# A change to a kernel

A Trainium2 kernel in raw Bass. Each change is traced through the code before it is run; then its result is given, and at the end why.

## The inputs

From the reference program:

~~~python
D_MODEL = 1024
BATCH = 1
SEQ = 512
DEPTH = 1
DEC_BATCH = 8
DEC_SEQ = 1
PAST_LEN = 1024
PAGE_SIZE = 128
D_RNN = D_MODEL
LRU_BLOCKS = 16
LRU_BW = D_RNN // LRU_BLOCKS
CONV_W = 4
LRU_C = 8.0
N_HEADS = 8
HEAD_DIM = 64
N_KV = 2
GROUP = N_HEADS // N_KV
D_Q = N_HEADS * HEAD_DIM
D_KV = N_KV * HEAD_DIM
ROPE_DIM = HEAD_DIM // 4
ROPE_THETA = 500000.0
CMP_LEN = 32
CMP_STRIDE = 16
CMP_HID = 256
SLC_BLOCK = 64
N_SEL = 16
WINDOW = 512
Q_BLOCK = 64
N_EXPERTS = 32
TOP_K = 4
D_FF = D_MODEL
SWIGLU_LIMIT = 7.0
SWIGLU_ALPHA = 1.702
EPS = 1e-6
NEG = -1e30
BIG = 1e30
kernel_name = 'hawk_nsa_moe_step'
~~~

The reference program's inputs, by name, type and shape:

~~~text
x_prompt: float32 [1, 512, 1024]
x_sample: float32 [8, 1, 1024]
page_table: int32 [8, 8]
cache_k_cmp: float32 [1, 80, 128, 2, 64]
cache_v_cmp: float32 [1, 80, 128, 2, 64]
cache_k_slc: float32 [1, 80, 128, 2, 64]
cache_v_slc: float32 [1, 80, 128, 2, 64]
cache_k_win: float32 [1, 8, 512, 2, 64]
cache_v_win: float32 [1, 8, 512, 2, 64]
state_h: float32 [1, 8, 1024]
state_conv: float32 [1, 8, 3, 1024]
g_mix: float32 [1, 1024]
w_in: float32 [1, 1024, 5400]
conv_w: float32 [1, 4, 1024]
conv_b: float32 [1, 1024]
lru_wa: float32 [1, 16, 64, 64]
lru_ba: float32 [1, 16, 64]
lru_wx: float32 [1, 16, 64, 64]
lru_bx: float32 [1, 16, 64]
lru_lambda: float32 [1, 1024]
g_q: float32 [1, 64]
g_k_cmp: float32 [1, 64]
g_k_slc: float32 [1, 64]
g_k_win: float32 [1, 64]
cmp_pos_k: float32 [1, 32, 64]
cmp_w1_k: float32 [1, 32, 64, 256]
cmp_w2_k: float32 [1, 256, 64]
cmp_pos_v: float32 [1, 32, 64]
cmp_w1_v: float32 [1, 32, 64, 256]
cmp_w2_v: float32 [1, 256, 64]
w_proj_a: float32 [1, 1024, 1024]
w_proj_b: float32 [1, 512, 1024]
w_out: float32 [1, 1024, 1024]
g_ffn: float32 [1, 1024]
router_w: float32 [1, 1024, 32]
router_b: float32 [1, 32]
exp_w_up: float32 [1, 32, 1024, 2048]
exp_b_up: float32 [1, 32, 2048]
exp_w_down: float32 [1, 32, 1024, 1024]
exp_b_down: float32 [1, 32, 1024]
~~~

## The kernel

This version passes the check below. Parts that the changes do not touch are left out, as marked.

~~~python
from contextlib import ExitStack
import math
import numpy as np
import concourse.bass as bass
from concourse import mybir
ALU = mybir.AluOpType
ACT = mybir.ActivationFunctionType
AX = mybir.AxisListType.X
F32 = mybir.dt.float32
I32 = mybir.dt.int32
U32 = mybir.dt.uint32
F32R = mybir.dt.float32r
P = 128
D = 1024
KD = D // P
NPR = 512
NSA = 8
NT = NPR + NSA
HN = NT // 2
QT_N = NPR // P
TT = QT_N + 1
PAST = 1024
PAGE = 128
NPG = PAST // PAGE
NPAGES = NSA * NPG
HD = 64
NKV = 2
NG = 4
NH = NKV * NG
NROW = NSA * NH
NHN = NH + 3 * NKV
QC = NH * HD
KVC = 6 * NKV * HD
TC = QC + KVC + 3 * NH
LP = 8
NCH = 32
CHS = PAST // 16
CF = 256
WIN = 512
NE = 32
TOPK = 4
RT = 5
RN = NT // RT
SLOTS = 5 * P
TRASH = NT
SCALE = HD ** -0.5
NEG = -1e30
EPS = 1e-6
LIMIT = 7.0
ALPHA = 1.702
SLOT = 4096
NSLOT = 6
ROUTER_IN = 80
VC = 3 * NKV * HD
class Steps:
    def __init__(self, eng, own):
        self.eng, self.own, self.n, self.last = eng, own, {}, None
    def __call__(self, ins, sem=None):
        sem = self.own if sem is None else sem
        self.n[id(sem)] = self.n.get(id(sem), 0) + 1
        ins.then_inc(sem, 1)
        self.last = (sem, self.n[id(sem)])
    def settle(self):
        self.eng.wait_ge(*self.last)
def ring_plan():
    return [("ar0", 1), ("ag0", 1), ("ar1", 1), ("ag1", 1),
            ("xsk", 2), ("w1k", 1), ("xsv", 2), ("w1v", 1),
            ("kslc", 2), ("vslc", 2), ("kwin", 1), ("vwin", 1),
            ("ga0", 1), ("gb0", 1), ("pa0", 1), ("pb0", 1),
            ("ga1", 1), ("gb1", 1), ("pa1", 1), ("pb1", 1),
            ("wo0", 1), ("wo1", 1)]
def build(nc, d):
    ctx = ExitStack()
    with ctx:
        def sb(name, shape, dt=F32):
            return ctx.enter_context(nc.sbuf_tensor(name, shape, dt))
        def sem(name):
            return ctx.enter_context(nc.semaphore(name))
        def both(name, cols):
            with nc.sbuf_tensor(name, [P, cols], F32) as plain:
                pass
            return plain, ctx.enter_context(nc.sbuf_tensor(name + "_rounded", [P, cols], F32R))
        ring, ring_r = both("ring", NSLOT * SLOT)
        slab, slab_r = both("slab", KD * TC)
# ... lines 85 to 93 left out
        ident = sb("ident", [P, P])
        SMALL = 1670
        small = sb("small", [P, SMALL])
        bank = ctx.enter_context(nc.psum_tensor("bank", [P, 8, 512], F32))
        at = [0]
        def part(n):
            at[0] += n
            assert at[0] <= SMALL
            return small[:, at[0] - n:at[0]]
# ... lines 103 to 129 left out
        ovf = part(2)
# ... lines 131 to 142 left out
        NFRONT = j
        eslot = [(NFRONT + c) % NSLOT for c in range(6)]
        ebase = [16 * loads[s] for s in eslot]
        def chunk(name, n=1):
            s = slot_of[name]
            return ring[:, s * SLOT:(s + n) * SLOT]
        def w8(name):
            return chunk(name).rearrange("p (k n) -> p k n", k=KD)
# ... lines 151 to 153 left out
        A = slab[:, 0:4 * NT].rearrange("p (m t) -> p m t", m=4)
        V = slab[:, 4 * NT:8 * NT].rearrange("p (m t) -> p m t", m=4)
        IX = slab[:, 8 * NT:12 * NT].rearrange("p (m t) -> p m t", m=4)
        Y = slab[:, 12 * NT:20 * NT].rearrange("p (m t) -> p m t", m=KD)
# ... lines 158 to 163 left out
        PR = slab[:, 0:2048].rearrange("p (b h k) -> p b h k", b=2, h=2)
        PT = slab[:, 2048:4096].rearrange("p (b h k) -> p b h k", b=2, h=2)
# ... lines 166 to 180 left out
        OA = [x.rearrange("p (g v e) -> p g v e", g=NG, v=NKV) for x in (qf[:, 576:1088], slab[:, 5120:5632])]
# ... lines 182 to 185 left out
        mb = slab[:, 5200:5200 + NT]
        sq_rows = oT_st[:, 0:D]
        xm = slab[:, 5120:5120 + 3 * D].rearrange("p (b n) -> p b n", b=3)
        tn = slab[:, 8288:8288 + 2048].rearrange("p (b n) -> p b n", b=2)
        kvf = kvraw[:, :, :].rearrange("p t c -> p (t c)")
        tT = kvf[:, 0:KD * P].rearrange("p (k t) -> p k t", k=KD)
        xr = kvf[:, 1024:1024 + 2048].rearrange("p (b n) -> p b n", b=2)
        lg = kvf[:, 3072:3072 + RT * NE].rearrange("p (t e) -> p t e", t=RT)
        oh = kvf[:, 3232:3232 + 4 * NE].rearrange("p (k e) -> p k e", k=4)
        gd = kvf[:, 3360:3360 + NE]
        gdT = kvf[:, 3392:3392 + P]
        rj = kvf[:, 3520:3520 + 128]
        gffn = qf[:, 0:D]
        bdn = qf[0:NE, D:2 * D]
        rw = oT_st[:, 0:0]
        qtf = qT[:, :, :].rearrange("p g t -> p (g t)")
        rwt = qtf[:, 0:KD * NE].rearrange("p (k e) -> p k e", k=KD)
        rcon = qtf[:, 256:256 + 4 * NE + 128 + 8]
        rbias, iota_e, slot_e, tri = rcon[:, 0:32], rcon[:, 32:64], rcon[:, 64:96], rcon[:, 96:96 + RN]
        tokid = rcon[:, 200:200 + RT].bitcast(I32)
        m4 = qtf[:, 520:520 + RT * NE].rearrange("p (t e) -> p t e", t=RT)
        mx8 = qtf[:, 680:680 + RT * 8].rearrange("p (t k) -> p t k", t=RT)
        ix8 = qtf[:, 720:720 + RT * 8].rearrange("p (t k) -> p t k", t=RT)
        ixf = qtf[:, 760:760 + RT * 4].rearrange("p (t k) -> p t k", t=RT)
        gate = qtf[:, 780:780 + RT * 4].rearrange("p (t k) -> p t k", t=RT)
        rs = qtf[:, 800:832]
        posn = qtf[:, 832:832 + RT * NE].rearrange("p (t e) -> p t e", t=RT)
        dst = qtf[:, 992:992 + RT * 4].rearrange("p (t k) -> p t k", t=RT)
        dsti = qtf[:, 1012:1012 + RT * 4].rearrange("p (t k) -> p t k", t=RT)
        pairs = qtf[:, 1032:1032 + RT * 8].rearrange("p (t k x) -> p t k x", t=RT, k=4)
        ohall = xn[:, 0:2, :].rearrange("p k t -> p (k t)")[:, 0:RT * 4 * NE]\
            .rearrange("p (t k e) -> p t k e", t=RT, k=4)
        bup = oT_st[:, D:D + 512].rearrange("p (e c) -> p e c", e=NE)
        GX = [slab[:, b * D:(b + 1) * D] for b in (0, 1)]
        XT = [slab[:, (2 + b) * D:(3 + b) * D].rearrange("p (k t) -> p k t", k=KD) for b in (0, 1)]
        HH, HL = [slab_r[:, (4 + b) * D:(5 + b) * D].rearrange("p (k t) -> p k t", k=KD) for b in (0, 1)]
        HHf = slab_r[:, 4 * D:5 * D].bitcast(F32)
        YR = [slab[:, (6 + b) * D:(7 + b) * D] for b in (0, 1)]
        AA = [slab[:, 8192 + b * 512:8704 + b * 512] for b in (0, 1)]
        UU = [slab[:, 9216 + b * 512:9728 + b * 512] for b in (0, 1)]
        SG = [wide[:, SLOT + b * 512:SLOT + (b + 1) * 512] for b in (0, 1)]
        bu2 = [wide[:, SLOT + 1024 + b * 16:SLOT + 1040 + b * 16] for b in (0, 1)]
        WH = [xn_r[:, 0:SLOT], wide_r[:, 0:SLOT]]
        WHf = [w.bitcast(F32) for w in WH]
        trow = nc.dram_tensor("token_rows", (NT + P, D), F32).ap()
        table = nc.dram_tensor("slot_table", (NE * SLOTS, 2), I32).ap()
        S = {n: sem(n) for n in """
# ... lines 233 to 240 left out
            ga_done pa_done gb_done pb_done sg_ready m_ready
            wo_done router_in xm_ready ss2 rstd2 t_ready t_turned t_copied lg_done ex_in ex_done gd_ready gd_turned
            gd_copied bd_done y0_ready m4_ready pos_done ent_ready table_in scattered bup_in ovf_ready
            xg_in ent_in x_turned xt_ready ring_used up_read sig_ready h_ready hh_ready hl_ready wh_ready wl_ready y_scaled y_added
            outs_done cache_out""".split()}
        x_rows_in, t_out = ([sem(f"{n}{b}") for b in (0, 1)] for n in ("x_rows_in", "t_out"))
        y0_out = [sem(f"y0_out{b}") for b in range(3)]
        x_in, wtok_in = ([sem(f"{n}{c}") for c in range(4)] for n in ("x_in", "wtok_in"))
        ring_in = [sem(f"ring_in{i}") for i in range(NSLOT)]
# ... lines 250 to 260 left out
        def halves(pair, n=HN):
            return bank[:, 2 * pair:2 * pair + 2, 0:n]
        def expert_slot(c):
            return ring[:, eslot[c] * SLOT:(eslot[c] + 1) * SLOT]
        def expert_slot_low(c):
            return ring_r[:, eslot[c] * SLOT:(eslot[c] + 1) * SLOT]
        def split(x):
            return x.rearrange("p (h t) -> p h t", h=2)
        def fraction(k):
            return P if k < QT_N else NSA
# ... lines 271 to 277 left out
        before = {}
# ... lines 279 to 285 left out
        def some_pages(eng, dst, pool, signal, first, n):
            with eng.Fori(first // 4, (first + n) // 4) as i:
                rows = [eng.value_load(pagetab[0:1, bass.ds(4 * i + u, 1)].bitcast(I32), min_val=0, max_val=d["n_phys"] - 1)
                        for u in range(4)]
                for u, page in enumerate(rows):
                    eng.dma_start(dst[:, bass.ds((4 * i + u) * P, P)], pool[bass.ds(page * P, P), :]).then_inc(signal, 16)
        @block.sync
        def _(sp):
# ... lines 294 to 297 left out
            def slots_free(name):
                for other in dict.fromkeys(before[name]):
                    sp.wait_ge(*frees[other])
            def load(name, src):
                slots_free(name)
                sp.dma_start(chunk(name)[:, 0:src.shape[1]], src).then_inc(ring_in[slot_of[name]], 16)
            def load_pages(name, pool, signal, pages=NPAGES):
                slots_free(name)
                some_pages(sp, chunk(name, 2), pool, signal, 0, pages)
# ... lines 307 to 336 left out
            def expert_chunk(e, c):
                dst = ring[:, eslot[c] * SLOT:(eslot[c] + 1) * SLOT]
                if c < 4:
                    q = order[c]
                    src = d["w_up"][bass.ds(e * D, D), q * 512:(q + 1) * 512].rearrange("(k p) n -> p k n", p=P)
                    dst = dst.rearrange("p (k n) -> p k n", k=KD)
                else:
                    src = d["w_down"][bass.ds(e * D + (c - 4) * 512, 512), :].rearrange("(f p) n -> p f n", p=P)
                    dst = dst.rearrange("p (f n) -> p f n", f=4)
                sp.dma_start(dst, src).then_inc(ring_in[eslot[c]], 16)
# ... lines 347 to 349 left out
            with sp.Fori(1, NE) as e:
                for c in range(6):
                    sp.wait_ge(S["ring_used"], 6 * e + c - 5)
                    expert_chunk(e, c)
            sp.wait_ge(S["ovf_ready"], 1)
            most = sp.value_load(ovf[0:1, 1:2].bitcast(I32), min_val=0, max_val=NT)
            with sp.If(most > P):
# ... lines 357 to 362 left out
        def _(pe):
            mm = pe.matmul
            def two_halves(pair, lhsT, rhs, first, last):
                for h in (0, 1):
                    r = mm(bank[:, 2 * pair + h, 0:HN], lhsT, rhs[:, h * HN:(h + 1) * HN], start=first, stop=last)
                return r
# ... lines 369 to 452 left out
            def hidden_prompt(v):
                w1 = chunk(("w1k", "w1v")[v]).rearrange("p (x l f) -> p x l f", x=2, l=LP)
                pe.wait_ge(S["xp_ready"], v + 1)
                for f in range(2):
                    if v or f:
                        pe.wait_ge(S["ghp_raw"], 2 * v + f)
                    for x in range(2):
                        for l in range(LP):
                            r = mm(bank[:, 6, 66 * x:66 * x + 66], w1[:, x, l, f * P:(f + 1) * P], xp[:, v, l, :],
                                   start=l == 0, stop=l == LP - 1)
                    r.then_inc(S["cp_done"], 1)
# ... lines 464 to 559 left out
            R = slice(0, NROW)
# ... lines 561 to 624 left out
            for m in range(KD):
                c = slice((m % 4) * P, (m % 4 + 1) * P)
                for x, (name, done, ks) in enumerate((("ga", "ga_done", KD), ("pa", "pa_done", KD),
# ... lines 628 to 645 left out
                    if m == 0 and x == 0:
                        pe.wait_ge(S["smp_dve"], 7)
                        pe.transpose(bank[0:HD, 7, 0:NROW], oS[R, :], ident[R, R]).then_inc(S["smp_pe"], 1)
            def out_rows(t):
                if t >= 2:
                    pe.wait_ge(S["xm_ready"], t - 1)
                for h in range(2):
                    w = w8(f"wo{h}")
                    if t == 0:
                        pe.wait_ge(ring_in[slot_of[f"wo{h}"]], count_of[f"wo{h}"])
                    for k in range(KD):
                        r = mm(bank[0:RN, 6 * (t % 2) + h, :], mT[:, k, t * RN:(t + 1) * RN], w[:, k, :],
                               start=k == 0, stop=k == KD - 1)
                r.then_inc(S["wo_done"], 1)
            def places(t):
                pe.wait_ge(S["m4_ready"], t + 1)
                if t == RT - 1:
                    pe.wait_ge(S["ent_ready"], t)
                for u in range(t + 1):
                    lhs = tri if u == t else onesm[:, 0:RN]
                    r = mm(bank[0:RN, 5, P:P + NE], lhs[0:RN, :], m4[0:RN, u, :], start=u == 0, stop=u == t)
                if t == RT - 1:
                    for u in range(RT):
                        r = mm(bank[0:RN, 5, P + NE:P + 2 * NE], onesm[0:RN, 0:RN], m4[0:RN, u, :],
                               start=u == 0, stop=u == RT - 1)
                r.then_inc(S["pos_done"], 1)
            def turn_tile(t):
                pe.wait_ge(S["t_ready"], t + 1)
                if t >= 2:
                    pe.wait_ge(S["y0_ready"], t - 1)
                for k in range(KD):
                    r = pe.transpose(bank[:, 2 + k // 4, (k % 4) * P:(k % 4) * P + RN], tn[0:RN, t % 2, k * P:(k + 1) * P],
                                     ident[0:RN, 0:RN])
                r.then_inc(S["t_turned"], 1)
            def logits(t):
                pe.wait_ge(S["t_copied"], t + 1)
                if t >= 1:
                    pe.wait_ge(S["m4_ready"], t)
                for k in range(KD):
                    r = mm(bank[0:RN, 4, t * NE:(t + 1) * NE], tT[:, k, 0:RN], rwt[:, k, :], start=k == 0, stop=k == KD - 1)
                r.then_inc(S["lg_done"], 1)
            def turn_gates(t):
                pe.wait_ge(S["gd_ready"], t + 1)
                pe.wait_ge(S["ent_ready"], t + 1)
                if t == RT - 1:
                    pe.wait_ge(S["ovf_ready"], 1)
                pe.transpose(bank[0:NE, 5, 0:RN], gd[0:RN, :], ident[0:RN, 0:RN]).then_inc(S["gd_turned"], 1)
            def down_biases(t):
                pe.wait_ge(S["gd_copied"], t + 1)
                if t == RT - 1:
                    pe.wait_ge(S["y0_ready"], t)
                for h in range(2):
                    r = mm(bank[0:RN, 2 + h, :], gdT[0:NE, 0:RN], bdn[:, h * 512:(h + 1) * 512], start=True, stop=True)
                r.then_inc(S["bd_done"], 1)
            pe.wait_ge(S["m_ready"], KD)
            for t in range(RT + 2):
                if t < RT:
                    out_rows(t)
                if t == 1:
                    pe.wait_ge(S["router_in"], ROUTER_IN)
                if t >= 2:
                    places(t - 2)
                if 1 <= t <= RT:
                    turn_tile(t - 1)
                if 2 <= t < RT:
                    turn_gates(t - 2)
                if 1 <= t <= RT:
                    logits(t - 1)
                if t >= RT:
                    turn_gates(t - 2)
                if t >= 2:
                    down_biases(t - 2)
            def turn_rows(n, par):
                pe.wait_ge(S["xg_in"], 16 * n + 16)
                pe.wait_ge(S["xt_ready"], n + 1)
                for k in range(KD):
                    r = pe.transpose(bank[:, 6 + k // 4, (k % 4) * P:(k % 4 + 1) * P], GX[par][:, k * P:(k + 1) * P], ident[:, :])
                r.then_inc(S["x_turned"], 1)
            def block_of(n, par, following):
                for c in range(4):
                    pe.wait_ge(ring_in[eslot[c]], 16 * n + 16 + ebase[c])
                    if c == 0:
                        pe.wait_ge(S["xt_ready"], n + 2)
                    pe.wait_ge(S["up_read"], 4 * n + c + 1)
                    w = ring[:, eslot[c] * SLOT:(eslot[c] + 1) * SLOT].rearrange("p (k n) -> p k n", k=KD)
                    for f in range(4):
                        for k in range(KD):
                            r = mm(bank[:, c, f * P:(f + 1) * P], w[:, k, f * P:(f + 1) * P], XT[par][:, k, :],
                                   start=k == 0, stop=k == KD - 1)
                    r.then_inc(S["ring_used"], 1)
                for c in (4, 5):
                    pe.wait_ge(S["wl_ready"], 2 * n + c - 3)
                    pe.wait_ge(S["hl_ready"], 2 * n + c - 3)
                    if c == 4:
                        pe.wait_ge(S["y_scaled"], n + 1)
                    elif following:
                        turn_rows(n + 1, 1 - par)
                    wl = expert_slot_low(c).rearrange("p (f n) -> p f n", f=4)
                    wh = WH[c - 4].rearrange("p (f n) -> p f n", f=4)
                    for f in range(4):
                        k = 4 * (c - 4) + f
                        for h in range(2):
                            cols = slice(h * 512, (h + 1) * 512)
                            for x, (a, w) in enumerate(((HH, wh), (HH, wl), (HL, wh))):
                                r = mm(bank[:, 4 + h, :], a[:, k, :], w[:, f, cols],
                                       start=k == 0 and x == 0, stop=k == KD - 1 and x == 2)
                    r.then_inc(S["ring_used"], 1)
# ... lines 753 to 759 left out
            block_of(NE - 1, 1, False)
            pe.wait_ge(S["ovf_ready"], 1)
            most = pe.value_load(ovf[0:1, 1:2].bitcast(I32), min_val=0, max_val=NT)
            with pe.If(most > P):
                with pe.Fori(0, NE) as e:
# ... lines 765 to 768 left out
        def _(act):
# ... lines 770 to 780 left out
            def turned_queries(t):
                act.wait_ge(S["qk_turned"], t + 1)
                m = fraction(t)
                fn(qT[:, :, t * P:t * P + m], bank[:, 6, 0:NG * m].rearrange("p (g n) -> p g n", g=NG), ACT.Copy)\
                    .then_inc(S["qk_act"], 1)
            for t in range(TT):
# ... lines 787 to 790 left out
                fn(kvraw[0:m, t, 0:512], bank[0:m, b + 1, :], ACT.Copy)
                fn(kvraw[0:m, t, 512:792], bank[0:m, b + 2, 0:280], ACT.Copy).then_inc(S["tok_copied"], 1)
                act.wait_ge(S["ss_ready"], t + 1)
                fn(rsq[0:m, t, :], ssq[0:m, t, :], ACT.Sqrt, scale=1.0 / HD, bias=eps1[0:m, 0:1]).then_inc(S["rs_root"], 1)
                if t >= 1:
                    turned_queries(t - 1)
            def gates_of(m):
                j = m % 4
                act.wait_ge(S["r_done"], m + 1)
                if m >= 4:
                    act.wait_ge(S["y_ready"], j + 1)
                fn(split(A[:, j, :]), halves(2), ACT.Tanh, scale=0.5, bias=hb[:, 0, m:m + 1]).then_inc(S["th_ready"], 1)
                act.wait_ge(S["i_done"], m + 1)
                fn(split(IX[:, j, :]), halves(3), ACT.Tanh, scale=0.5, bias=hb[:, 1, m:m + 1]).then_inc(S["ti_ready"], 1)
# ... lines 805 to 818 left out
            for m in range(KD):
# ... lines 820 to 823 left out
                fn(xpp[:, m % 2, 3 + HN:3 + NPR], bank[:, 1, 0:NPR - HN], ACT.Copy)
                fn(xps[:, m, :, 3], bank[:, 1, NPR - HN:HN], ACT.Copy).then_inc(S["ar_copied"], 1)
                if m == 0:
                    turned_queries(TT - 1)
# ... lines 828 to 835 left out
            def part_copies(v):
                for u in range(4 * v, 4 * v + 4):
                    act.wait_ge(S["cs_done"], u + 1)
                    if u >= 2:
                        act.wait_ge(S["gh_raw"], u - 1)
                    else:
                        act.wait_ge(S["y_ready"], KD)
                    fn(p1c[:, u % 2, :], bank[:, 2 * (u % 3) + 1, :], ACT.Copy).then_inc(S["p1_copied"], 1)
            def prompt_parts(v):
                for f in range(2):
                    act.wait_ge(S["cp_done"], 2 * v + f + 1)
                    act.wait_ge(S["gh_raw"], 4 * v + 4)
                    if v or f:
                        act.wait_ge(S["ghp_raw"], 2 * v + f)
                    fn(p1c[:, 0, 0:66], bank[:, 6, 66:132], ACT.Copy).then_inc(S["pp_copied"], 1)
            def gelus(v):
                act.wait_ge(S["ghp_raw"], 2 * v + 2)
                for f in range(2):
                    bias = cbias[:, 2 * v + f:2 * v + f + 1]
                    fn(ghp[:, v, f, :], ghp[:, v, f, :], ACT.Gelu_apprx_tanh, bias=bias)
                    x = gh[:, v, f, :, :]
                    fn(x, x, ACT.Gelu_apprx_tanh, bias=bias).then_inc(S["gh_gelu"], 1)
# ... lines 858 to 884 left out
            def turned(i):
                kind, qt, b, g = items[i]
                act.wait_ge(S["att_pa"], i + 1)
                if kind == "out":
                    fn(oT[:, :, qt * P:(qt + 1) * P], bank[:, 4, :].rearrange("p (g t) -> p g t", g=NG), ACT.Copy)\
                        .then_inc(S["att_ta"], 1)
                    return
                if i >= 2:
                    act.wait_ge(S["att_pv"], n_v[i - 2])
                if kind == "cmp":
                    fn(PT[:, i % 2, 0, 0:256], bank[:, 4, 0:256], ACT.Copy).then_inc(S["att_ta"], 1)
                else:
                    n = (qt + 1) * P
                    fn(PT[:, i % 2, :, 0:n], bank[:, 4:6, 0:n], ACT.Copy).then_inc(S["att_ta"], 1)
            act.wait_ge(S["ck_done"], 2)
            fn(ckT[:, :], bank[:, 0, :], ACT.Copy)
            fn(cv[:, :, :], bank[:, 2, :].rearrange("p (t c) -> p t c", t=4), ACT.Copy).then_inc(S["ck_act"], 1)
            act.wait_ge(S["ck_copied"], 2 * NG)
            exponentials(0)
            R = slice(0, NROW)
# ... lines 905 to 917 left out
                else:
                    src, out = bank[R, 5, 1:WIN], sw[R, 1:WIN]
                fn(out, src, ACT.Exp, scale=SCALE, bias=stat[R, 8:9], accum_out=stat[R, 9:10]).then_inc(S["smp_act"], 1)
            for m in range(KD):
                for x, done in ((0, "ga_done"), (1, "gb_done")):
                    act.wait_ge(S[done], m + 1)
                    if m >= 1:
                        act.wait_ge(S["m_ready"], m)
                    fn(split(sg[:, x, :]), halves(2 * x), ACT.Tanh, scale=0.5).then_inc(S["sg_ready"], 1)
            for t in range(RT + 2):
                if 1 <= t <= RT:
                    act.wait_ge(S["t_turned"], t)
                    if t >= 2:
                        act.wait_ge(S["lg_done"], t - 1)
                    fn(tT[:, :, 0:RN], bank[:, 2:4, :].rearrange("p b (k t) -> p (b k) t", k=4)[:, :, 0:RN], ACT.Copy)\
                        .then_inc(S["t_copied"], 1)
                if t >= 2:
                    act.wait_ge(S["gd_turned"], t - 1)
                    if t >= 3:
                        act.wait_ge(S["bd_done"], t - 2)
                    fn(gdT[0:NE, 0:RN], bank[0:NE, 5, 0:RN], ACT.Copy).then_inc(S["gd_copied"], 1)
                if t < RT:
                    act.wait_ge(S["xm_ready"], t + 1)
                    fn(sq_rows[0:RN, :], xm[0:RN, t % 3, :], ACT.Square, accum_out=stat[0:RN, 0:1]).then_inc(S["ss2"], 1)
                    act.wait_ge(S["ss2"], t + 1)
                    fn(stat[0:RN, 1:2], stat[0:RN, 0:1], ACT.Sqrt, scale=1.0 / D, bias=eps1[0:RN, 0:1]).then_inc(S["rstd2"], 1)
                if 1 <= t <= RT:
                    act.wait_ge(S["ex_in"], t)
                    x = ixf[0:RN, t - 1, :]
                    fn(x, x, ACT.Exp, bias=stat[0:RN, 2:3], accum_out=stat[0:RN, 3:4]).then_inc(S["ex_done"], 1)
            act.sem_inc(S["xt_ready"], 1)
            act.sem_inc(S["y_scaled"], 1)
            def turned_rows(n, par):
                act.wait_ge(S["x_turned"], n + 1)
                fn(XT[par][:, :, :], bank[:, 6:8, :].rearrange("p b (k t) -> p (b k) t", k=4), ACT.Copy)\
                    .then_inc(S["xt_ready"], 1)
            def block_of(n, par, following):
                for hf in range(2):
                    act.wait_ge(S["up_read"], 4 * n + 2 * hf + 5)
                    fn(SG[hf], AA[hf], ACT.Sigmoid, scale=ALPHA).then_inc(S["sig_ready"], 1)
                    if hf == 0:
                        act.wait_ge(ring_in[eslot[4]], 16 * n + 16 + ebase[4])
                        fn(WH[0], expert_slot(4), ACT.Copy).then_inc(S["wh_ready"], 1)
                    act.wait_ge(S["h_ready"], 2 * n + hf + 1)
                    fn(HH[:, 4 * hf:4 * hf + 4, :].rearrange("p f t -> p (f t)"), UU[hf], ACT.Copy)\
                        .then_inc(S["hh_ready"], 1)
                    if hf == 0:
                        act.wait_ge(ring_in[eslot[5]], 16 * n + 16 + ebase[5])
                        fn(WH[1], expert_slot(5), ACT.Copy).then_inc(S["wh_ready"], 1)
                if following:
                    turned_rows(n + 1, 1 - par)
                act.wait_ge(S["ring_used"], 6 * n + 6)
                fn(YR[par].rearrange("p (b n) -> p b n", b=2), bank[:, 4:6, :], ACT.Copy, scale=entf[par][:, 1:2])\
                    .then_inc(S["y_scaled"], 1)
            turned_rows(0, 0)
# ... lines 973 to 976 left out
            block_of(NE - 1, 1, False)
            act.wait_ge(S["ovf_ready"], 1)
            most = act.value_load(ovf[0:1, 1:2].bitcast(I32), min_val=0, max_val=NT)
            with act.If(most > P):
                with act.Fori(0, NE) as e:
# ... lines 982 to 985 left out
        def _(dve):
            v = nc.vector
            mine = Steps(dve, S["dve_steps"])
            def one(ins, sem=None):
                mine(ins, sem)
                mine.settle()
            one(v.memset(eps1[:, :], EPS))
            dve.wait_ge(S["small_in"], 16)
            one(v.tensor_scalar(lt[:, 0, :], lruv[:, :, 7], -1.0, None, ALU.mult))
            one(v.tensor_tensor(lt[:, 0, :], lt[:, 0, :], lruv[:, :, 7], ALU.max))
            v.tensor_scalar(negc[:, :, :], cmask[:, :, :], 1.0, -NEG, ALU.subtract, ALU.mult).then_inc(S["lam_ready"], 1)
            dve.wait_ge(S["x_root"], 1)
# ... lines 998 to 1019 left out
            def turned_keys(t):
                dve.wait_ge(S["qk_turned"], t + 1)
                m = fraction(t)
                v.tensor_copy(kT[:, :, t * P:t * P + m], bank[:, 7, 0:3 * m].rearrange("p (b n) -> p b n", b=3))\
                    .then_inc(S["qk_dve"], 1)
# ... lines 1025 to 1066 left out
            def gated_input(m):
                dve.wait_ge(S["ti_ready"], m + 1)
                x = IX[:, m % 4, :]
                one(v.scalar_tensor_tensor(x, x, 1.0, xc[:, m % 2, :], ALU.add, ALU.mult))
# ... lines 1071 to 1102 left out
            def prompt_rows(vv):
                src = kT[:, 0, 0:NPR] if vv == 0 else bank[:, 7, :]
                src = src.rearrange("p (c l two) -> p two l c", c=NCH, l=LP)
                for kv in range(2):
                    for l2 in range(2):
                        mine(v.tensor_copy(xp[l2 * HD:(l2 + 1) * HD, vv, :, kv * NCH:(kv + 1) * NCH],
                                           src[kv * HD:(kv + 1) * HD, l2, :, :]))
                one(v.tensor_copy(xp[:, vv, :, 64:66], posc[:, vv, :, :]), S["xp_ready"])
# ... lines 1111 to 1211 left out
            def sample_queries():
                one(v.memset(qbd[:, :], 0.0))
                one(v.memset(qz[:, :], 0.0))
                for kv in range(NKV):
                    r0 = slice(kv * HD, (kv + 1) * HD)
                    one(v.tensor_copy(qbd[r0, :].rearrange("p (n g v) -> p v g n", n=NSA, g=NG)[:, kv, :, :], qT[r0, :, NPR:NT]))
                for n in range(NSA):
                    one(v.tensor_copy(qz[:, n * (NROW + NH):n * (NROW + NH) + NH], qbd[:, n * NH:(n + 1) * NH]),
                        S["smp_dve"] if n == NSA - 1 else None)
# ... lines 1221 to 1232 left out
            R = slice(0, NROW)
            def sel(x, m, w):
                return x.rearrange("p (a o) -> p a o", o=1).to_broadcast([NROW, m, w])
# ... lines 1236 to 1272 left out
            def branch_turned(b, tiles):
                dve.wait_ge(S["smp_act"], 3 - b)
                w, wn = stat[R, 17 + b:18 + b], stat[R, 19 + b:20 + b]
                one(v.tensor_tensor(w, stat[R, 9:10], stat[R, 12:13], ALU.add))
                one(v.reciprocal(w, w))
                one(v.tensor_tensor(w, w, stat[R, 1 + b:2 + b], ALU.mult))
                one(v.tensor_tensor(wn, w, stat[R, 12:13], ALU.mult))
                dve.wait_ge(S["smp_pe"], 8 - 2 * b)
                one(v.tensor_copy(pt[:, 0:tiles * NROW], bank[:, 6, 0:tiles * NROW]), S["smp_dve"])
            def branch_out(b):
                dve.wait_ge(S["smp_pe"], 9 - 2 * b)
                x = sw2[R, :].rearrange("p (a e) -> p a e", e=HD)
                one(v.tensor_tensor(x.rearrange("p (b a) e -> p b a e", b=2), bank[R, 2 - 2 * b:4 - 2 * b, :].rearrange("p b (a e) -> p b a e", e=HD),
                                    sel16[R, :].rearrange("p (b a o) -> p b a o", b=2, o=1).to_broadcast([NROW, 2, 8, HD]), ALU.mult))
                one(v.tensor_reduce(sw2o[R, :], sw2[R, :].rearrange("p (a e) -> p e a", e=HD), AX, ALU.add))
                one(v.scalar_tensor_tensor(oS[R, :], vn[:, b, :], stat[R, 19 + b:20 + b], oS[R, :], ALU.mult, ALU.add))
                one(v.scalar_tensor_tensor(oS[R, :], sw2o[R, :], stat[R, 17 + b:18 + b], oS[R, :], ALU.mult, ALU.add), S["smp_dve"])
# ... lines 1290 to 1326 left out
            N = slice(0, RN)
            def residual(t):
                dve.wait_ge(S["wo_done"], t + 1)
                dve.wait_ge(x_rows_in[t % 2], 16 * (t // 2 + 1))
                if t >= 3:
                    dve.wait_ge(y0_out[t % 3], 16)
                b = 6 * (t % 2)
                one(v.scalar_tensor_tensor(xm[N, t % 3, :].rearrange("p (h n) -> p h n", h=2), bank[N, b:b + 2, :], 0.5,
                                           xr[N, t % 2, :].rearrange("p (h n) -> p h n", h=2), ALU.mult, ALU.add), S["xm_ready"])
            def normalise(t):
                dve.wait_ge(S["rstd2"], t + 1)
                one(v.reciprocal(stat[N, 4:5], stat[N, 1:2]))
                if t >= 2:
                    dve.wait_ge(t_out[t % 2], 16 * (t // 2))
                    dve.wait_ge(S["t_turned"], t - 1)
                if t == 0:
                    dve.wait_ge(S["router_in"], ROUTER_IN)
                one(v.scalar_tensor_tensor(tn[N, t % 2, :], xm[N, t % 3, :], stat[N, 4:5], gffn[N, :], ALU.mult, ALU.mult),
                    S["t_ready"])
            def choose(t):
                dve.wait_ge(S["lg_done"], t + 1)
                one(v.tensor_tensor(lg[N, t, :], bank[N, 4, t * NE:(t + 1) * NE], rbias[N, :], ALU.add))
                one(v.max(mx8[N, t, :], lg[N, t, :]))
                mine(v.tensor_scalar(stat[N, 2:3], mx8[N, t, 0:1], -1.0, None, ALU.mult))
                one(v.tensor_copy(ixf[N, t, :], mx8[N, t, 0:4]), S["ex_in"])
                one(v.max_index(ix8[N, t, :].bitcast(U32), mx8[N, t, :], lg[N, t, :]))
                one(v.tensor_copy(rs[N, 0:4], ix8[N, t, 0:4].bitcast(U32)))
                for k in range(TOPK):
                    mine(v.tensor_scalar(ohall[N, t, k, :], iota_e[N, :], rs[N, k:k + 1], None, ALU.is_equal))
                mine.settle()
                one(v.tensor_reduce(m4[N, t, :], ohall[N, t, :, :].rearrange("p k e -> p e k"), AX, ALU.add), S["m4_ready"])
                dve.wait_ge(S["ex_done"], t + 1)
                one(v.reciprocal(stat[N, 5:6], stat[N, 3:4]))
                one(v.tensor_scalar(gate[N, t, :], ixf[N, t, :], stat[N, 5:6], None, ALU.mult))
                if t >= 1:
                    dve.wait_ge(S["gd_turned"], t)
                one(v.tensor_scalar(gd[N, :], ohall[N, t, 0, :], gate[N, t, 0:1], None, ALU.mult))
                for k in range(1, TOPK):
                    one(v.scalar_tensor_tensor(gd[N, :], ohall[N, t, k, :], gate[N, t, k:k + 1], gd[N, :], ALU.mult, ALU.add),
                        S["gd_ready"] if k == TOPK - 1 else None)
            def places(t):
                dve.wait_ge(S["pos_done"], t + 1)
                one(v.tensor_tensor(posn[N, t, :], bank[N, 5, P:P + NE], slot_e[N, :], ALU.add))
                x = ohall[N, t, :, :]
                one(v.tensor_tensor(x, x, posn[N, t, :].rearrange("p (o e) -> p o e", o=1).to_broadcast([RN, 4, NE]), ALU.mult))
                mine(v.tensor_copy(pairs[N, t, :, 0].bitcast(I32), tokid[N, t:t + 1].to_broadcast([RN, 4])))
                mine(v.tensor_copy(pairs[N, t, :, 1], gate[N, t, :]))
                one(v.tensor_reduce(dst[N, t, :], x, AX, ALU.add))
                one(v.tensor_copy(dsti[N, t, :].bitcast(I32), dst[N, t, :]), S["ent_ready"])
            def first_rows(t):
                dve.wait_ge(S["bd_done"], t + 1)
                x = xm[N, t % 3, :].rearrange("p (h n) -> p h n", h=2)
                one(v.tensor_tensor(x, x, bank[N, 2:4, :], ALU.add), S["y0_ready"])
            for t in range(RT + 2):
                if t < RT:
                    residual(t)
                if t >= 2:
                    places(t - 2)
                if t == RT + 1:
                    one(v.tensor_reduce(ovf[N, 0:1], bank[N, 5, P + NE:P + 2 * NE], AX, ALU.max))
                    one(v.tensor_copy(ovf[N, 1:2].bitcast(I32), ovf[N, 0:1]), S["ovf_ready"])
                if t < RT:
                    normalise(t)
                if 1 <= t <= RT:
                    choose(t - 1)
                if t >= 2:
                    first_rows(t - 2)
            dve.wait_ge(S["bup_in"], 16)
            dve.sem_inc(S["up_read"], 4)
            def block_of(n, e, par):
                one_bias = bu2[par]
                v.tensor_copy(one_bias, bup[:, bass.ds(e, 1), :].rearrange("p o c -> p (o c)")).then_inc(S["bias_ready"], 1)
                dve.wait_ge(S["bias_ready"], n + 1)
                for hf in range(2):
                    dve.wait_ge(S["ring_used"], 6 * n + 2 * hf + 1)
                    for f in range(4):
                        c = 4 * hf + f
                        r = v.tensor_scalar(AA[hf][:, f * P:(f + 1) * P], bank[:, 2 * hf, f * P:(f + 1) * P],
                                            one_bias[:, c:c + 1], LIMIT, ALU.add, ALU.min)
                    r.then_inc(S["up_read"], 1)
                    dve.wait_ge(S["ring_used"], 6 * n + 2 * hf + 2)
                    for f in range(4):
                        c = KD + 4 * hf + f
                        r = v.tensor_scalar(UU[hf][:, f * P:(f + 1) * P], bank[:, 2 * hf + 1, f * P:(f + 1) * P],
                                            one_bias[:, c:c + 1], LIMIT, ALU.add, ALU.min)
                    r.then_inc(S["up_read"], 1)
                    dve.wait_ge(S["up_read"], 4 * n + 2 * hf + 6)
                    v.tensor_scalar(UU[hf], UU[hf], -LIMIT, 1.0, ALU.max, ALU.add).then_inc(S["u_ready"], 1)
                    dve.wait_ge(S["u_ready"], 2 * n + hf + 1)
                    v.tensor_tensor(UU[hf], UU[hf], AA[hf], ALU.mult).then_inc(S["ua_ready"], 1)
                    dve.wait_ge(S["ua_ready"], 2 * n + hf + 1)
                    dve.wait_ge(S["sig_ready"], 2 * n + hf + 1)
                    v.tensor_tensor(UU[hf], UU[hf], SG[hf], ALU.mult).then_inc(S["h_ready"], 1)
                    dve.wait_ge(S["hh_ready"], 2 * n + hf + 1)
                    half = slice(4 * hf, 4 * hf + 4)
                    v.tensor_tensor(HL[:, half, :].rearrange("p f t -> p (f t)"), UU[hf],
                                    HHf[:, hf * 512:(hf + 1) * 512], ALU.subtract).then_inc(S["hl_ready"], 1)
                    if hf == 0:
                        for c in (4, 5):
                            dve.wait_ge(S["wh_ready"], 2 * n + c - 3)
                            v.tensor_tensor(expert_slot_low(c), expert_slot(c), WHf[c - 4], ALU.subtract).then_inc(S["wl_ready"], 1)
            with dve.Fori(0, NE // 2) as pair:
                block_of(2 * pair, 2 * pair, 0)
                block_of(2 * pair + 1, 2 * pair + 1, 1)
            dve.wait_ge(S["ovf_ready"], 1)
            most = dve.value_load(ovf[0:1, 1:2].bitcast(I32), min_val=0, max_val=NT)
            with dve.If(most > P):
                with dve.Fori(0, NE) as e:
# ... lines 1435 to 1437 left out
        def _(pool):
            dma = pool.dma_start
            dma(ident[:, :], d["ident"]).then_inc(S["ident_in"], 16)
            dma(pagetab[0:1, :].bitcast(I32), d["pages"]).then_inc(S["page_in"], 16)
            dma(gain.rearrange("p h c -> p (h c)"), d["gains"]).then_inc(S["gains_in"], 16)
            pool.wait_ge(S["qk_ready"], TT)
# ... lines 1444 to 1471 left out
            dma(tokid, d["tokid"]).then_inc(S["router_in"], 16)
            def first_rows_out(t):
                pool.wait_ge(S["y0_ready"], t + 1)
                dma(d["y"][t * RN:(t + 1) * RN, :], xm[0:RN, t % 3, :]).then_inc(y0_out[t % 3], 16)
            pool.wait_ge(S["kv_out"], 16 * (TT + 1))
            for t in range(2):
                dma(xr[0:RN, t, :], d["x_rows"][t * RN:(t + 1) * RN, :]).then_inc(x_rows_in[t], 16)
            pool.wait_ge(S["m_ready"], KD)
            dma(bup.rearrange("p e c -> p (e c)"), d["b_up"]).then_inc(S["bup_in"], 16)
            pool.wait_ge(S["table_in"], 48)
            for t in range(RT + 2):
                if t < RT:
                    pool.wait_ge(S["t_ready"], t + 1)
                    dma(trow[t * RN:(t + 1) * RN, :], tn[0:RN, t % 2, :]).then_inc(t_out[t % 2], 16)
                if t + 2 < RT:
                    dma(xr[0:RN, t % 2, :], d["x_rows"][(t + 2) * RN:(t + 3) * RN, :]).then_inc(x_rows_in[t % 2], 16)
                if t >= 2:
                    pool.wait_ge(S["ent_ready"], t - 1)
                    for k in range(TOPK):
                        pool.indirect_dma_start(out=table, out_offset=bass.IndirectOffsetOnAxis(ap=dsti[0:RN, t - 2, k:k + 1].bitcast(U32), axis=0),
                                                in_=pairs[0:RN, t - 2, k, :].bitcast(I32), in_offset=None)\
                            .then_inc(S["scattered"], 16)
                    if t < RT + 1:
                        first_rows_out(t - 2)
            pool.wait_ge(S["scattered"], 16 * RT * TOPK)
            for b in (0, 1):
                pool.wait_ge(t_out[b], 16 * ((RT + 1 - b) // 2))
            def gather(n, par, row):
                dma(ent[par][:, :], table[bass.ds(row, P), :]).then_inc(S["ent_in"], 16)
                pool.wait_ge(S["ent_in"], 16 * n + 16)
                pool.sem_inc(S["pool_steps"], 1)
                pool.indirect_dma_start(out=GX[par][:, :], out_offset=None, in_=trow[:, :],
                                        in_offset=bass.IndirectOffsetOnAxis(ap=ent[par][:, 0:1].bitcast(U32), axis=0))\
                    .then_inc(S["xg_in"], 16)
            def add_rows(n, par):
                pool.wait_ge(S["y_scaled"], n + 2)
                pool.sem_inc(S["pool_steps"], 1)
                pool.indirect_dma_start(out=d["y"][:, :], out_offset=bass.IndirectOffsetOnAxis(ap=ent[par][:, 0:1].bitcast(U32), axis=0),
                                        in_=YR[par], in_offset=None, compute_op=ALU.add).then_inc(S["y_added"], 16)
                pool.wait_ge(S["y_added"], 16 * n + 16)
            gather(0, 0, 0)
            first_rows_out(RT - 1)
            for b in range(3):
                pool.wait_ge(y0_out[b], 16 * ((RT + 2 - b) // 3))
            gather(1, 1, SLOTS)
            with pool.Fori(0, NE // 2 - 1) as pair:
                for b in range(2):
                    add_rows(2 * pair + b, b)
                    gather(2 * pair + (b + 2), b, (2 * pair + (b + 2)) * SLOTS)
            add_rows(NE - 2, 0)
            add_rows(NE - 1, 1)
            pool.wait_ge(S["ovf_ready"], 1)
            most = pool.value_load(ovf[0:1, 1:2].bitcast(I32), min_val=0, max_val=NT)
            with pool.If(most > P):
                with pool.Fori(0, NE) as e:
# ... lines 1527 to 1530 left out
def _constants():
# ... lines 1532 to 1534 left out
    c["causal"] = np.where(k <= q, 0.0, NEG).astype(f)
    c["ident"] = np.eye(P, dtype=f)
    cm = np.zeros((P, QT_N, 32), f)
    for t in range(QT_N):
# ... lines 1539 to 1559 left out
    c["iota16"] = np.tile(np.arange(16, dtype=f), (P, 1))
    n, ch = np.arange(512) // CHS, np.arange(512) % CHS
    c["smask"] = np.where((n[None, :] == rn[:, None]) & (ch < CHS - 1)[None, :], 0.0, NEG).astype(f)
    c["rcon"] = np.concatenate([np.tile(np.arange(NE, dtype=f), (P, 1)), np.tile(np.arange(NE, dtype=f) * SLOTS, (P, 1)),
# ... lines 1564 to 1568 left out
def _layouts(x):
# ... lines 1570 to 1588 left out
    def cols(a):
        k = a.shape[0] // P
        return a.reshape(k, P, 2, 512).transpose(2, 1, 0, 3).reshape(2, P, k * 512)
# ... lines 1592 to 1609 left out
    gains = np.concatenate([np.tile(x["g_q"][0], NH)] + [np.tile(x[n][0], NKV) for n in ("g_k_cmp", "g_k_slc", "g_k_win")])
# ... lines 1611 to 1643 left out
_OUTPUTS = {"y": (NT + P, D), "o_kv": (NT, KVC), "o_kwin": (P, NSA, WIN), "o_vwin": (NSA, WIN, P),
            "o_h": (P, KD, 9), "o_pconv": (P, KD, 3), "o_sconv": (P, KD, NSA, 4)}
def kernel(**inputs):
# ... lines 1647 to 1650 left out
    d = {n: nc.dram_tensor("in_" + n, a.shape, mybir.dt.from_np(a.dtype), kind="ExternalInput").ap() for n, a in arrays.items()}
    d |= {n: nc.dram_tensor("out_" + n, s, F32, kind="ExternalOutput").ap() for n, s in _OUTPUTS.items()}
# ... lines 1653 to 1670 left out
~~~

## The check

Each version is built for the chip and then run in the instruction-level simulator with its race detector on. The run must end, and the outputs must be finite and agree with the reference within bounds. A version can fail by a data race, a semaphore race, a deadlock, NaN or inf, wrong values, a read of memory that it has not written, or a refusal by the build. The simulator fills memory that was never written with NaN and refuses most reads of bytes that still belong to an earlier tile.

## Change 1, to the kernel above

~~~diff
--- before.py
+++ after.py
@@ -192,9 +192,8 @@
         xr = kvf[:, 1024:1024 + 2048].rearrange("p (b n) -> p b n", b=2)
         lg = kvf[:, 3072:3072 + RT * NE].rearrange("p (t e) -> p t e", t=RT)
         oh = kvf[:, 3232:3232 + 4 * NE].rearrange("p (k e) -> p k e", k=4)
-        gd = kvf[:, 3360:3360 + NE]
+        gd = [kvf[:, 3360:3360 + NE], kvf[:, 3520:3520 + NE]]
         gdT = kvf[:, 3392:3392 + P]
-        rj = kvf[:, 3520:3520 + 128]
         gffn = qf[:, 0:D]
         bdn = qf[0:NE, D:2 * D]
         rw = oT_st[:, 0:0]
@@ -687,9 +686,9 @@
             def turn_gates(t):
                 pe.wait_ge(S["gd_ready"], t + 1)
                 pe.wait_ge(S["ent_ready"], t + 1)
-                if t == RT - 1:
+                if t >= RT - 2:
                     pe.wait_ge(S["ovf_ready"], 1)
-                pe.transpose(bank[0:NE, 5, 0:RN], gd[0:RN, :], ident[0:RN, 0:RN]).then_inc(S["gd_turned"], 1)
+                pe.transpose(bank[0:NE, 5, 0:RN], gd[t % 2][0:RN, :], ident[0:RN, 0:RN]).then_inc(S["gd_turned"], 1)
             def down_biases(t):
                 pe.wait_ge(S["gd_copied"], t + 1)
                 if t == RT - 1:
@@ -703,7 +702,7 @@
                     out_rows(t)
                 if t == 1:
                     pe.wait_ge(S["router_in"], ROUTER_IN)
-                if t >= 2:
+                if 2 <= t <= RT:
                     places(t - 2)
                 if 1 <= t <= RT:
                     turn_tile(t - 1)
@@ -711,6 +710,8 @@
                     turn_gates(t - 2)
                 if 1 <= t <= RT:
                     logits(t - 1)
+                if t == RT:
+                    places(RT - 1)
                 if t >= RT:
                     turn_gates(t - 2)
                 if t >= 2:
@@ -924,6 +925,11 @@
                     if m >= 1:
                         act.wait_ge(S["m_ready"], m)
                     fn(split(sg[:, x, :]), halves(2 * x), ACT.Tanh, scale=0.5).then_inc(S["sg_ready"], 1)
+            def turned_gates(t):
+                act.wait_ge(S["gd_turned"], t + 1)
+                if t >= 1:
+                    act.wait_ge(S["bd_done"], t)
+                fn(gdT[0:NE, 0:RN], bank[0:NE, 5, 0:RN], ACT.Copy).then_inc(S["gd_copied"], 1)
             for t in range(RT + 2):
                 if 1 <= t <= RT:
                     act.wait_ge(S["t_turned"], t)
@@ -931,11 +937,8 @@
                         act.wait_ge(S["lg_done"], t - 1)
                     fn(tT[:, :, 0:RN], bank[:, 2:4, :].rearrange("p b (k t) -> p (b k) t", k=4)[:, :, 0:RN], ACT.Copy)\
                         .then_inc(S["t_copied"], 1)
-                if t >= 2:
-                    act.wait_ge(S["gd_turned"], t - 1)
-                    if t >= 3:
-                        act.wait_ge(S["bd_done"], t - 2)
-                    fn(gdT[0:NE, 0:RN], bank[0:NE, 5, 0:RN], ACT.Copy).then_inc(S["gd_copied"], 1)
+                if 2 <= t < RT:
+                    turned_gates(t - 2)
                 if t < RT:
                     act.wait_ge(S["xm_ready"], t + 1)
                     fn(sq_rows[0:RN, :], xm[0:RN, t % 3, :], ACT.Square, accum_out=stat[0:RN, 0:1]).then_inc(S["ss2"], 1)
@@ -945,6 +948,8 @@
                     act.wait_ge(S["ex_in"], t)
                     x = ixf[0:RN, t - 1, :]
                     fn(x, x, ACT.Exp, bias=stat[0:RN, 2:3], accum_out=stat[0:RN, 3:4]).then_inc(S["ex_done"], 1)
+                if t >= RT:
+                    turned_gates(t - 2)
             act.sem_inc(S["xt_ready"], 1)
             act.sem_inc(S["y_scaled"], 1)
             def turned_rows(n, par):
@@ -1358,11 +1363,12 @@
                 dve.wait_ge(S["ex_done"], t + 1)
                 one(v.reciprocal(stat[N, 5:6], stat[N, 3:4]))
                 one(v.tensor_scalar(gate[N, t, :], ixf[N, t, :], stat[N, 5:6], None, ALU.mult))
-                if t >= 1:
-                    dve.wait_ge(S["gd_turned"], t)
-                one(v.tensor_scalar(gd[N, :], ohall[N, t, 0, :], gate[N, t, 0:1], None, ALU.mult))
+                if t >= 2:
+                    dve.wait_ge(S["gd_turned"], t - 1)
+                g = gd[t % 2][N, :]
+                one(v.tensor_scalar(g, ohall[N, t, 0, :], gate[N, t, 0:1], None, ALU.mult))
                 for k in range(1, TOPK):
-                    one(v.scalar_tensor_tensor(gd[N, :], ohall[N, t, k, :], gate[N, t, k:k + 1], gd[N, :], ALU.mult, ALU.add),
+                    one(v.scalar_tensor_tensor(g, ohall[N, t, k, :], gate[N, t, k:k + 1], g, ALU.mult, ALU.add),
                         S["gd_ready"] if k == TOPK - 1 else None)
             def places(t):
                 dve.wait_ge(S["pos_done"], t + 1)
@@ -1380,18 +1386,20 @@
             for t in range(RT + 2):
                 if t < RT:
                     residual(t)
-                if t >= 2:
+                if 2 <= t <= RT:
                     places(t - 2)
-                if t == RT + 1:
-                    one(v.tensor_reduce(ovf[N, 0:1], bank[N, 5, P + NE:P + 2 * NE], AX, ALU.max))
-                    one(v.tensor_copy(ovf[N, 1:2].bitcast(I32), ovf[N, 0:1]), S["ovf_ready"])
                 if t < RT:
                     normalise(t)
                 if 1 <= t <= RT:
                     choose(t - 1)
+                if t == RT:
+                    places(RT - 1)
+                    one(v.tensor_reduce(ovf[N, 0:1], bank[N, 5, P + NE:P + 2 * NE], AX, ALU.max))
+                    one(v.tensor_copy(ovf[N, 1:2].bitcast(I32), ovf[N, 0:1]), S["ovf_ready"])
                 if t >= 2:
                     first_rows(t - 2)
             dve.wait_ge(S["bup_in"], 16)
+            dve.wait_ge(y0_out[0], 32)
             dve.sem_inc(S["up_read"], 4)
             def block_of(n, e, par):
                 one_bias = bu2[par]
@@ -1491,7 +1499,7 @@
                         pool.indirect_dma_start(out=table, out_offset=bass.IndirectOffsetOnAxis(ap=dsti[0:RN, t - 2, k:k + 1].bitcast(U32), axis=0),
                                                 in_=pairs[0:RN, t - 2, k, :].bitcast(I32), in_offset=None)\
                             .then_inc(S["scattered"], 16)
-                    if t < RT + 1:
+                    if t < RT:
                         first_rows_out(t - 2)
             pool.wait_ge(S["scattered"], 16 * RT * TOPK)
             for b in (0, 1):
@@ -1510,6 +1518,7 @@
                                         in_=YR[par], in_offset=None, compute_op=ALU.add).then_inc(S["y_added"], 16)
                 pool.wait_ge(S["y_added"], 16 * n + 16)
             gather(0, 0, 0)
+            first_rows_out(RT - 2)
             first_rows_out(RT - 1)
             for b in range(3):
                 pool.wait_ge(y0_out[b], 16 * ((RT + 2 - b) // 3))
~~~

### Trace

1. The diff, hunk by hunk.
 - Names: `gd` becomes two buffers, kvf 3360:3392 and 3520:3552; `rj` (3520:3648) goes.
 - PE `turn_gates`: the `ovf_ready` wait now covers t = 3 and 4; the transpose into bank 5 reads `gd[t % 2]`.
 - PE loop: `places(4)` moves from trip 6 to trip 5, after `logits(4)` and before `turn_gates(3)`.
 - ACT: the gdT copy becomes `turned_gates`; copies 3 and 4 move behind the Exp.
 - DVE `choose`: the `gd_turned` wait is one looser, from t = 2.
 - DVE loop: `places(4)` and the ovf reduction move to trip 5, after `choose(4)`; a `y0_out[0]` wait for 32 is added before `up_read` gets 4.
 - Pool: `first_rows_out(3)` moves behind `gather(0)`.

2. Storage for `gd[1]`. The tile kvf covers TT = 5 rows of 792 columns, 3960 in all, because the copies fill 0:792. gdT ends at 3520, so 3520:3552 overlaps none of the printed new names. The old contents are tile 4, columns 352:384. Could an earlier reader still hold them? The first write is in `choose(1)`, after `residual(0)`, which waits on `x_rows_in[0]`; Pool issues that DMA only after `pool.wait_ge(S["kv_out"], 16 * (TT + 1))`. PE's earlier readers precede `wo_done` in PE order, and ACT's precede its `ss2` and `ex_done` increments, which reach DVE first. All 104 rows by 32 columns are written by the k = 0 `tensor_scalar` before any read. No printed line uses `rj`; left-out lines cannot be checked for it.

3. Does the looser wait let DVE overwrite a `gd` that PE still reads? `choose(t)` for t >= 2 waits `gd_turned` >= t - 1, which is `turn_gates(t-2)`, the last reader of the same buffer. Choose 2 waits 1, choose 3 waits 2, choose 4 waits 3. Choose 0 and 1 each take a fresh buffer. PE reads after `gd_ready` t + 1. Closed for every trip.

4. Deadlock, last trips, written as queues.
 - PE t=4: out_rows4, places2, turn_tile3, turn_gates2, logits3, down_biases2. t=5: places3, turn_tile4, logits4, places4, turn_gates3, down_biases3. t=6: turn_gates4, down_biases4.
 - DVE t=4: residual4, places2, normalise4, choose3, first2. t=5: places3, choose4, places4, ovf, first3. t=6: first4.
 - ACT t=4: tT copy3, turned_gates2, square4, exp3. t=5: copy4, exp4, turned_gates3. t=6: turned_gates4.
 
 PE places3 needs `m4_ready` 4 from choose3; that needs `lg_done` 4 from logits3, earlier on PE. turn_tile4 needs `t_ready` 5 and `y0_ready` 3, both from DVE t=4; first2 needs `bd_done` 3, from PE t=4. logits4 needs copy4, which needs `t_turned` 5 and `lg_done` 4. choose4 needs `lg_done` 5, then `ex_done` 5; exp4 precedes turned_gates3 on ACT, so it does not wait for the later turn. This is the placement that matters: had the gate copy stayed ahead, exp4 would wait on turn_gates3, which waits on ovf, which follows choose4. places4 on PE needs `m4_ready` 5 and `ent_ready` 4; DVE places4 needs `pos_done` 5; ovf follows; turn_gates3 is then released, then turned_gates3, down_biases3 and first3. No cycle.

5. Early trips: t=2 on PE is out_rows2, places0, turn_tile1, turn_gates0, logits1, down_biases0. turn_gates0 needs `gd_ready` 1 and `ent_ready` 1, from choose0 (DVE t=1) and places0 (DVE t=2, ahead of choose1). ACT takes copy1, turned_gates0, square2, exp1, as before. The middle trip t=3 has the same order. No cycle here either.

6. Bank 5 conflicts. The Trainium skill's PSUM page says any two engines on one bank and quadrant at once collide, whatever the columns, so each access needs ordering. PE places3 follows down_biases2, which waited `gd_copied` 3, so ACT is out; turn_gates2 had waited `ent_ready` 3, so DVE is out. PE places4 waits `ent_ready` 4, after DVE's read in places3. Does turn_gates3 meet DVE reading positions 4 or the ovf counts? It waits `ovf_ready` 1, and `one` settles the preceding reduction; DVE reads no bank 5 later. turn_gates4 follows down_biases3, which waited `gd_copied` 4. The second group's start in places4 clears only bits; the first group is already complete and its data stays.

7. Banks 2 to 4. turn_tile4 waits `y0_ready` 3. down_biases3 comes after logits4, which waited `t_copied` 5. down_biases4 waits `y0_ready` 4, DVE's read in first3. logits4 waits `m4_ready` 4, after choose3 read bank 4. gdT: copy 3 waits `bd_done` 3 and copy 4 waits `bd_done` 4, matching the old t - 2. Ordered.

8. In-place `ohall`: `choose(4)` reads tile 4 for gates before `places(4)` multiplies it, in DVE order and settled. `stat[:, 2:3]` is rewritten in choose4 after choose3 waited `ex_done` 4. Nothing is left open.

9. The delayed DMA from xm[0], slab 5120:6144. In the expert phase HL is slab_r 5120:6144. Could DVE overwrite it while `first_rows_out(3)` is still reading? `dve.wait_ge(y0_out[0], 32)` counts trips 0 and 3 at 16 each, and stands before any block. The second DMA is issued only after `y0_ready` 4, hence after residual3 waited for 16, so the two increments cannot mix. HH is 4096:5120 and misses xm.

10. xm[1] (tile 4) and xm[2] lie under YR[0] and YR[1]. ACT writes YR[0] after `ring_used` 6; before that increment PE ran `turn_rows(1)`, waiting `xg_in` 32 from `gather(1)`, issued after Pool waited `y0_out` for 32, 32, 16. That still covers every first-row DMA.

11. Does the new DVE wait hang? Pool reaches `first_rows_out(3)` after the scatters (`ent_ready` 5, from DVE t=5), `t_out` and `gather(0)`; none needs DVE beyond its loop. `y0_ready` 4 and 5 precede the wait. The accumulating writes to `d["y"]` still follow all `y0_out` waits. PE's banks 2 and 3 in block 0 remain held by `up_read` 4, after first4.

12. Forecast: no fault follows from the printed lines. The riskiest new access is the bank 5 transpose of gates 3 after the earlier places4; it is closed by `if t >= RT - 2: pe.wait_ge(S["ovf_ready"], 1)`. The later xm[0] read is closed by the added `y0_out[0]` wait. The residue is an unseen use of `rj` or `gd`. A pass is expected.

Verdict before the run: it passes the check (chance of passing: 90 in 100).

### Result

The version passed the check.

## Why change 1 passed

A near version failed with a data race:

~~~text
RaceCondition: Single-core race (core 0)
WRITE(slab_rounded) without proper synchronization with prior op READ(slab) that updates y0_out0 to 32, but this WRITE only waited on y0_out0 >= 16. The prior op is SDMA packets on SWDGE queue 0 (qPoolDynamic) engines 0,1,2,3,4,5,6,7,8,9,10,11,12,13,14 (#94 on engine 0).
Prior Instruction I-8500 :  PL DMACopy wait:S[y0_ready]>=4 out=[dt.float32@out_y_set+319488:[[1024, 104], [1, 1024]]] in=[dt.float32@slab_set+5120:[[10432, 104], [1, 1024]]] queue=qPoolDynamic mode=Copy oob_is_err=True cce_op=AluOpType.bypass single_packet=False ant_dge_precooked=False  update:S[y0_out0]+=16
[cut]
~~~

From that version to this one:

~~~diff
--- before.py
+++ after.py
@@ -1400,4 +1400,5 @@
                     first_rows(t - 2)
             dve.wait_ge(S["bup_in"], 16)
+            dve.wait_ge(y0_out[0], 32)
             dve.sem_inc(S["up_read"], 4)
             def block_of(n, e, par):
~~~

The easiest place to break was the late DMA out of `xm[0]`. The change moves `first_rows_out(RT - 2)`, tile 3 in `xm[0]` (slab 5120:6144), behind `gather(0, 0, 0)`. `HL` is `slab_r` 5120:6144, the same bytes, and DVE writes it in block 0. Of the gathers, those writes need only `gather(0)` (`xg_in` 16), which is issued before the DMA, so without the new line nothing on their path waits for it. DVE's only earlier wait on that semaphore, in `residual(3)`, is for 16, the trip of tile 0.

The added `dve.wait_ge(y0_out[0], 32)` stands before every block and counts both trips, 16 + 16.

The near version lacks just that line. Its message names the read of slab at 5120 that takes `y0_out0` to 32, and a write through `slab_rounded` that "only waited on y0_out0 >= 16". The writing instruction is cut; it is likely DVE's `HL` subtraction.

In the starting kernel the DMA stood before the last scatters and `gather(0)` on the same Pool queue, so likely their completion covered its read: the DMA page says that, within one queue of one SDMA engine, a later descriptor's completion guarantees that an earlier one has finished reading.

The other risk, a cycle through `ovf_ready`, is avoided because `turned_gates(3)` follows the Exp on ACT and `places(4)` precedes `turn_gates(3)` on PE. No run with either order reversed beside the `ovf_ready` wait in `turn_gates(3)` is shown.

On a chip. No chip run of this version is shown, and a pass in the simulator leaves that open.

The trace in hindsight. Step 9 decided it: it matched `xm[0]` with `HL`, counted 32 as two trips, and placed the wait before any block. The pass settles, for the simulator, step 2's doubt about unseen `rj` users and step 12's residue; both rested on left-out lines. Step 4's remark on the old copy order agrees with the code, but no run of that order with the new `ovf_ready` wait in `turn_gates(3)` is shown.

To carry over. When a DMA out of a buffer is issued later than a gather that starts the next phase, find which tile view reuses those bytes and check that its writer waits, itself or through other engines' waits, for that DMA's full cumulative count or for something later that covers its read, not only for an earlier trip's.
